# A change to a kernel

A Trainium2 kernel in raw Bass. Each change is traced through the code before it is run; then its result is given, and at the end why.

## The inputs

From the reference program:

~~~python
D_MODEL = 1024
BATCH = 1
SEQ = 256
DEPTH = 2
GRID_W = 64
CTX_LEN = 256
EPS = 1e-6
HEAD_DIM = 64
ATT_HEADS = D_MODEL // 128
ATT_KV_HEADS = ATT_HEADS // 4
ATT_GROUP = ATT_HEADS // ATT_KV_HEADS
WINDOW = 128
BLOCK = 128
ROPE_THETA = 10000.0
ATT_W = ATT_HEADS * HEAD_DIM
KV_W = ATT_KV_HEADS * HEAD_DIM
GLA_HEADS = D_MODEL // 256
GLA_DK = 64
GLA_DV = 64
GLA_LOWRANK = 16
GLA_TAU = 16.0
GLA_CHUNK = 64
GLA_KW = GLA_HEADS * GLA_DK
GLA_VW = GLA_HEADS * GLA_DV
CONV_CH = D_MODEL // 4
CONV_K = 3
MIX_W = ATT_W + GLA_VW + CONV_CH
IN_SIZES = (ATT_W, KV_W, KV_W, GLA_KW, GLA_KW, GLA_VW, GLA_VW, GLA_VW, GLA_LOWRANK, GLA_LOWRANK, CONV_CH, CONV_CH, CONV_CH)
IN_W = ATT_W + 2 * KV_W + 2 * GLA_KW + 3 * GLA_VW + 2 * GLA_LOWRANK + 3 * CONV_CH
D_FF = ((8 * D_MODEL // 3 + 127) // 128) * 128
N_EXPERTS = 8
TOP_K = 2
D_FF_EXPERT = D_FF // 2
N_DENSE = (DEPTH + 1) // 2
N_MOE = DEPTH // 2
kernel_name = 'hybrid_parallel_heads_dit_block'
F32 = jnp.float32
def setup_inputs(seed: int = 0) -> dict:
    key = jax.random.key(seed)
    ks = jax.random.split(key, 24)
    D = D_MODEL
    nrm = lambda k, shape, s: jax.random.normal(k, shape, F32) * s
    return {
        'x': nrm(ks[0], (BATCH, SEQ, D), 1.0),
        'c': nrm(ks[1], (BATCH, D), 1.0),
        'ctx': nrm(ks[2], (BATCH, CTX_LEN, D), 1.0),
        'c_ctx': nrm(ks[3], (D,), 1.0),
        'w_mod': nrm(ks[4], (DEPTH, D, 6 * D), 0.5 * D ** -0.5),
        'b_mod': nrm(ks[5], (DEPTH, 6 * D), 0.02),
        'norm1_g': 1.0 + nrm(ks[6], (DEPTH, D), 0.05),
        'norm2_g': 1.0 + nrm(ks[7], (DEPTH, D), 0.05),
        'w_in': nrm(ks[8], (DEPTH, D, IN_W), D ** -0.5),
        'w_out': nrm(ks[9], (DEPTH, MIX_W, D), MIX_W ** -0.5),
        'attn_sink': nrm(ks[10], (DEPTH, ATT_HEADS), 0.5),
        'gla_w2_f': nrm(ks[11], (DEPTH, GLA_LOWRANK, GLA_KW), GLA_LOWRANK ** -0.5),
        'gla_b_f': nrm(ks[12], (DEPTH, GLA_KW), 0.5),
        'gla_w2_b': nrm(ks[13], (DEPTH, GLA_LOWRANK, GLA_KW), GLA_LOWRANK ** -0.5),
        'gla_b_b': nrm(ks[14], (DEPTH, GLA_KW), 0.5),
        'gla_norm_g': 1.0 + nrm(ks[15], (DEPTH, GLA_DV), 0.05),
        'conv_w': nrm(ks[16], (DEPTH, CONV_K, CONV_CH), CONV_K ** -0.5),
        'ffn_w_gu': nrm(ks[17], (N_DENSE, D, 2 * D_FF), D ** -0.5),
        'ffn_w_down': nrm(ks[18], (N_DENSE, D_FF, D), D_FF ** -0.5),
        'router_w': nrm(ks[19], (N_MOE, D, N_EXPERTS), D ** -0.5),
        'expert_w_gu': nrm(ks[20], (N_MOE, N_EXPERTS, D, 2 * D_FF_EXPERT), D ** -0.5),
        'expert_w_down': nrm(ks[21], (N_MOE, N_EXPERTS, D_FF_EXPERT, D), D_FF_EXPERT ** -0.5),
        'final_norm_g': 1.0 + nrm(ks[22], (D,), 0.05),
    }
def setup_inputs(seed=0):
    import zlib
    import numpy as np
    out = dict(_drawn_inputs(seed))
    spreads = {}
    factors = {'attn_sink': 27.296, 'gla_norm_g': 3.801}
    for name, (base, spread) in spreads.items():
        noise = np.random.default_rng([zlib.crc32(name.encode()), seed]).standard_normal(out[name].shape)
        drawn = base * np.exp(spread * noise) if base else spread * noise
        out[name] = __import__('jax').numpy.asarray(drawn.astype(out[name].dtype))
    for name, factor in factors.items():
        out[name] = (out[name] * factor).astype(out[name].dtype)
    return out
~~~

## The kernel

This version passes the check below. Parts that the changes do not touch are left out, as marked.

~~~python
from contextlib import ExitStack
import numpy as np
import concourse.bass as bass
from concourse import mybir
F32 = mybir.dt.float32
F32R = mybir.dt.float32r
I32 = mybir.dt.int32
U32 = mybir.dt.uint32
ALU = mybir.AluOpType
ACT = mybir.ActivationFunctionType
AX = mybir.AxisListType
P = 128
D = 1024
KT = D // P
CTX, LAT = 256, 256
T = CTX + LAT
# ... lines 17 to 19 left out
HEADS, HD = 8, 64
AT = HEADS * HD // P
CH = 64
# ... lines 23 to 27 left out
NE = 8
MODT = 6 * D // P
# ... lines 30 to 37 left out
def build(nc, d, out):
    ctx = ExitStack()
    with ctx:
        def sb(name, shape, dt=F32, stack=ctx):
            return stack.enter_context(nc.sbuf_tensor(name, shape, dt))
# ... lines 43 to 45 left out
        xT = sb("xT", [P, KT, T])
        ident = sb("ident", [P, P])
# ... lines 48 to 54 left out
        iota = sb("iota", [P, NE])
# ... lines 56 to 67 left out
        router = sb("router", [P, KT, NE])
        mod = sb("mod", [P, LAYERS, 2 * MODT])
# ... lines 70 to 83 left out
        logits = sb("logits", [P, 2, NE])
        top = sb("top", [P, 2, 8])
        topi = sb("topi", [P, 2, 8], U32)
# ... lines 87 to 92 stand in the diff
        region.close()
        gtt = sb("gtt", [P, 2, GT, T])
        gqp = sb("gqp", [P, 2, GT, T])
# ... lines 96 to 98 left out
        region = ExitStack()
# ... lines 100 to 102 left out
        region.close()
        region = ExitStack()
        htm = sb("htm", [P, 2, D], F32, region)
# ... lines 106 to 128 stand in the diff
        lk = sb("lk", [P, GT, T], F32, region)
        lq = sb("lq", [P, GT, T], F32, region)
# ... lines 131 to 134 left out
        cx = sb("cx", [P, 2, 2, LAT + 2], F32, region)
# ... lines 136 to 145 left out
        region = ExitStack()
        outT = sb("outT", [P, KT, LAT], F32, region)
# ... lines 148 to 155 left out
        ps = ctx.enter_context(nc.psum_tensor("ps", [P, 8, 512], F32))
        def sem(name):
            return ctx.enter_context(nc.semaphore(name))
# ... lines 159 to 205 left out
        mixlo = sems("mixlo", LAYERS)
# ... lines 207 to 219 left out
        alo_ready = sems("alo_ready", LAYERS)
# ... lines 221 to 231 left out
        moe_const = sem("moe_const")
        sel_ready = sem("sel_ready")
        pos_done = sem("pos_done")
        passes_ready = sem("passes_ready")
        htm_done = sem("htm_done")
        htm_out = sem("htm_out")
        pair_ready = sem("pair_ready")
# ... lines 239 to 251 stand in the diff
        act_order = sem("act_order")
        dve_order = sem("dve_order")
        def pairs(n0, n1):
            return [("mod", n // (MODT // 2), n % (MODT // 2) * 2 + h) for n in range(n0, n1) for h in range(2)]
# ... lines 256 to 274 left out
        weights0 = [p for p, unit in enumerate(stream0) if unit[0] != "mod"]
# ... lines 276 to 318 left out
        def _(sp):
# ... lines 320 to 347 left out
            sp.wait_ge(passes_ready, 1)
# ... lines 349 to 400 left out
        def att_tiles(l):
            return [2, 3] if l else [2, 3, 0, 1]
# ... lines 403 to 409 left out
        def _(pe):
# ... lines 411 to 503 left out
            def gla(l):
                reads = list(gla_reads(l))
                n_u = n_at = n_o = 0
                for dr in range(2):
# ... lines 508 to 524 left out
                    for step, t in enumerate(gla_tiles(dr)):
# ... lines 526 to 529 left out
                        for c in range(2):
                            for h in range(4):
                                p, hh = h // 2, h % 2
                                mm = nc.tensor.matmul(
# ... lines 534 to 543 left out
                        for p in range(GT):
                            mm = nc.tensor.matmul(ps[:, n_at % 2, 2 * p * P:2 * (p + 1) * P],
# ... lines 546 to 564 left out
                        for ci, c in enumerate(gla_chunks(dr)):
                            for h in range(4):
                                p, hh = h // 2, h % 2
                                o0 = h * P + hh * CH
                                mm = nc.tensor.matmul(
# ... lines 570 to 573 left out
                        mm.then_inc(o_done[l], 1)
                        n_o += 1
                pe.wait_ge(o_out[l], n_o)
                for j in range(AT + 1):
                    src = aq[:, j, CTX:T] if j < AT else ak[:, CTX:T]
                    mm = nc.tensor.matmul(ps[:, j // 2, (j % 2) * LAT:(j % 2) * LAT + LAT], rot[:, :], src,
                                          start=True, stop=True)
                mm.then_inc(rot_done[l], 1)
# ... lines 582 to 585 left out
                for f in range(GT):
                    for n, t in enumerate(reads):
                        mm = nc.tensor.transpose(ps[:, 4 + f, t * P:(t + 1) * P],
                                                 gb[:, n // 2, (n % 2) * 256 + f * P:(n % 2) * 256 + (f + 1) * P],
                                                 ident[:, :])
                    mm.then_inc(yT_done[l], 1)
            def attention(l):
# ... lines 593 to 604 left out
                def turn(i):
                    if i == 1:
                        pe.wait_ge(mixlo[l], GT)
# ... lines 608 to 610 left out
                    for k in range(keys(i)):
                        mm = nc.tensor.transpose(ps[:, 3 + i % 2, k * P:(k + 1) * P],
                                                 prob[:, i % 3, k * P:(k + 1) * P], ident[:, :])
                    mm.then_inc(pT_done[l], 1)
                def pv(i):
                    n, h = i // HEADS, i % HEADS
                    pe.wait_ge(pT_out[l], i + 1)
                    if h == 0 and n >= 2:
                        pe.wait_ge(alo_ready[l], n - 1)
                    kv = CH * (h % 2)
                    for k in range(keys(i)):
                        mm = nc.tensor.matmul(ps[kv:kv + HD, 5 + n % 2, h // 2 * P:(h // 2 + 1) * P],
                                              vt[:, k, kv:kv + HD], probT[:, i % 2, k * P:(k + 1) * P],
                                              start=(k == 0), stop=(k == keys(i) - 1))
                    mm.then_inc(pv_done[l], 1)
# ... lines 626 to 636 left out
            def out_projection(l):
# ... lines 638 to 640 left out
                pe.wait_ge(mixlo[l], 4)
                pe.wait_ge(p_ready[l], HEADS * n_att)
                def attended(k):
                    if k < AT:
                        pe.wait_ge(alo_ready[l], n_att)
# ... lines 646 to 656 left out
            def ffn(l, v0, blocks):
                c0 = q_col(l)
                with pe.Fori(0, blocks) as i:
# ... lines 660 to 669 left out
                    for m in range(KT):
# ... lines 671 to 674 left out
                        if m >= 2:
                            pe.wait_ge(down_out[l], i * KT + m)
# ... lines 677 to 701 stand in the diff
                    pe.wait_ge(flo_ready[1], i * FJ + (j - 1))
# ... lines 703 to 708 stand in the diff
                with pe.Fori(0, n_pass) as i:
                    pe.wait_ge(hs_ready, i + 1)
                    for j in range(FJ):
                        for half in range(2):
# ... lines 713 to 716 left out
                            for kk in range(4):
# ... lines 718 to 720 left out
                                nc.tensor.matmul(o, hs_hi[:, k, :], wl, start=False, stop=False)
                                mm = nc.tensor.matmul(o, hs_lo[:, k, :], wh, start=False, stop=(k == KT - 1))
# ... lines 723 to 735 stand in the diff
                        s = v % H
                        for j, c, n, w in pieces[u]:
# ... lines 738 to 743 left out
                            mm = nc.tensor.matmul(o, elo[:, j, :], whi[:, s, w:w + n], start=False,
                                                  stop=(j == FJ - 1), skip_group_check=True)
                        mm.then_inc(split_used, 1)
# ... lines 747 to 756 stand in the diff
                    norm_sum(0, 2 * n - 4)
                    norm_sum(0, 2 * n - 3)
# ... lines 759 to 771 left out
            for k in range(KT):
                pe.wait_ge(hlo_done, KT * 3 + k + 1)
                for part in (hhi, hlo):
                    mm = nc.tensor.matmul(ps[0:NE, 7, 0:LAT], router[:, k, :], part[:, k, CTX:T].bitcast(F32),
                                          start=(k == 0 and part is hhi), stop=(k == KT - 1 and part is hlo))
            mm.then_inc(lgT_done, 1)
            for t in range(2):
                for k in range(KT):
                    for part in (hhi, hlo):
                        mm = nc.tensor.matmul(ps[:, 2 * t + k // 4, (k % 4) * P:(k % 4 + 1) * P],
                                              part[:, k, CTX + t * P:CTX + (t + 1) * P].bitcast(F32), ident[:, :],
                                              start=(part is hhi), stop=(part is hlo))
                mm.then_inc(htm_done, 1)
                if t == 0:
                    pe.wait_ge(lgT_out, 1)
                    for n in range(2):
                        mm = nc.tensor.transpose(ps[:, 7, n * NE:(n + 1) * NE], lgT[:, n * P:(n + 1) * P],
                                                 ident[0:NE, 0:NE])
                    mm.then_inc(lg_done, 1)
            pe.wait_ge(sel_ready, 1)
            pe.wait_ge(moe_const, 32)
# ... lines 793 to 798 left out
            pe.wait_ge(htm_out, 2)
# ... lines 800 to 803 left out
        def _(act):
            done = [0]
            def then(ins):
                done[0] += 1
                ins.then_inc(act_order, 1)
                act.wait_ge(act_order, done[0])
            act.dma_start(c_raw[:, :], d["c"]).then_inc(c_in, 16)
            act.dma_start(ident[:, :], d["ident"]).then_inc(ident_in, 16)
            act.dma_start(xT[:, :, :], d["x"]).then_inc(x_in, 16)
            def hi(v):
                split_hi(act, v, cols_of(v))
            def mod_rows(n):
                if n % 2:
# ... lines 817 to 820 left out
                    nc.scalar.activation(modrow[:, g % 2, :], ps[:, 7, :], ACT.Copy).then_inc(modrow_out, 1)
            def norm_squares(n, k):
# ... lines 823 to 826 left out
                nc.scalar.activation(sq[:, k % 2, c0:T], xT[:, k, c0:T], ACT.Square).then_inc(sq_ready, 1)
# ... lines 828 to 832 left out
            def norm_hi(n):
                c0 = first_col(n)
                for k in range(KT):
                    act.wait_ge(hf_ready, KT * n + k + 1)
                    nc.scalar.activation(hhi[:, k, c0:T], hf[:, k % 2, c0:T], ACT.Copy).then_inc(hhi_done, 1)
# ... lines 838 to 899 left out
            def gla(l):
                reads = list(gla_reads(l))
                n_o = 0
                for dr in range(2):
# ... lines 904 to 906 left out
                    for p in range(GT):
# ... lines 908 to 910 left out
                        for c in range(2):
                            rows = slice(c * CH, (c + 1) * CH)
                            ins = nc.scalar.activation(gkt[rows, :, c, p * P:(p + 1) * P],
                                                       ps[rows, 4 * dr + p, :].rearrange("p (t n) -> p t n", t=NTT),
                                                       ACT.Copy)
                        ins.then_inc(kt_out[l], 1)
# ... lines 917 to 919 left out
                    for step, t in enumerate(gla_tiles(dr)):
                        if l == 0:
                            mod_rows(PAIR_GLA + NTT * dr + step)
                        if t in reads:
                            act.wait_ge(o_done[l], n_o + 1)
                            nc.scalar.activation(
                                go[:, t, 256 * dr:256 * dr + 256].rearrange("p (g b n) -> p g b n", b=2, n=CH),
                                ps[:, 2 + n_o % 2, :].rearrange("p (g b n) -> p g b n", g=2, n=CH)[:, :, ::3, :],
                                ACT.Copy).then_inc(o_out[l], 1)
# ... lines 929 to 946 left out
            def attention(l):
# ... lines 948 to 957 left out
                for i in range(n_items + 4):
# ... lines 959 to 970 left out
                    if 2 <= i < n_items + 2:
# ... lines 972 to 975 left out
                        nc.scalar.activation(probT[:, j % 2, 0:keys(j) * P], ps[:, 3 + j % 2, 0:keys(j) * P],
                                             ACT.Copy).then_inc(pT_out[l], 1)
# ... lines 978 to 988 left out
            def ffn(l, v0, blocks):
                c0 = q_col(l)
                with act.Fori(0, blocks) as i:
                    for r in range(BLOCK):
# ... lines 993 to 999 left out
                        if r < 2 * FJ and r % 2 == 1:
                            act.wait_ge(fh_ready[l], i * FJ + (j + 1))
                            nc.scalar.activation(fhi[:, j, c0:T], hf[:, j % 2, c0:T], ACT.Copy
# ... lines 1003 to 1006 left out
            def slots_hi(i):
                act.wait_ge(gather_done, i + 1)
                nc.scalar.activation(hs_hi[:, :, :].rearrange("p k n -> p (k n)"),
                                     ps[:, 6:8, :].rearrange("p b n -> p (b n)"), ACT.Copy).then_inc(hs_half, 1)
            def act_hi(i, j):
                act.wait_ge(aT_done, i * FJ + (j + 1))
# ... lines 1013 to 1020 stand in the diff
                with act.Fori(0, n_pass) as i:
                    for r in range(BLOCK):
                        j = r // 2
                        if r < 2 * FJ and r % 2 == 1:
                            act.wait_ge(split_used, i * BLOCK + (v0 + r + 1))
                            if j >= 2:
                                act.wait_ge(fh_ready[1], i * FJ + (j - 1))
                            nc.scalar.activation(esg[:, j % 2, :], ps[:, j % 2, 0:P], ACT.Silu
                                                 ).then_inc(sg_ready[1], 1)
# ... lines 1030 to 1045 stand in the diff
            act.wait_ge(init_done, 1)
            for n in range(START_PAIRS):
                mod_rows(n)
# ... lines 1049 to 1067 left out
            act.wait_ge(mixlo[1], 4)
            act.wait_ge(alo_ready[1], len(att_tiles(1)))
            for dst, name in ((slots, "slots"), (before, "before")):
                act.dma_start(dst[:], d[name]).then_inc(moe_const, 16)
            out_projection(1)
            act.wait_ge(lgT_done, 1)
            nc.scalar.activation(lgT[:, :], ps[0:NE, 7, 0:LAT], ACT.Copy).then_inc(lgT_out, 1)
            for t in range(2):
# ... lines 1076 to 1081 stand in the diff
            for k in range(KT):
                norm_squares(4, k)
            norm_scale(4)
        @block.gpsimd
        def _(pool):
# ... lines 1087 to 1092 left out
            def ffn(l, blocks):
                c0 = q_col(l)
                with pool.Fori(0, blocks) as i:
                    for j in range(FJ):
# ... lines 1097 to 1102 stand in the diff
                    rows = slice(CH * (1 - n), CH * (2 - n))
                    for buf in (gqp[rows, n, :, :], gqb[rows, n, :, :], gkt[rows, :, n, :]):
                        ins = nc.gpsimd.memset(buf, 0.0)
                ins.then_inc(zeroed[l], 1)
                pool.wait_ge(y_ready[l], 1)
                for n in range(2):
                    ins = nc.gpsimd.memset(akz[CH * (1 - n):CH * (2 - n), n, :], 0.0)
                ins.then_inc(zeroed[l], 1)
            for name, dst in CONSTS(locals_=dict(
                    rot=rot, cos=cos, sin=sin, amask=amask, gmask=gmask, reset=reset, iota=iota, b_mod=b_mod,
# ... lines 1113 to 1115 left out
            norm_lo(0)
            zeros(0)
            norm_lo(1)
            ffn(0, 2)
# ... lines 1120 to 1125 stand in the diff
            done = [0]
            def then(ins):
                done[0] += 1
                ins.then_inc(dve_order, 1)
                dve.wait_ge(dve_order, done[0])
# ... lines 1131 to 1133 left out
            def mods_in(n):
                for g in range(taken[0], n):
                    l, m = g // (MODT // 4), g % (MODT // 4)
                    dve.wait_ge(modT_done, g + 1)
                    then(V.tensor_reduce(modsum[:, g % 2, :].rearrange("p (m j) -> p m j", j=2),
                                         ps[:, MOD_BANK(g), :].rearrange("p (m s n) -> p m n s", m=4, s=4
                                                                         )[:, :, 0:2, :], AX.X, ALU.add))
                    V.tensor_tensor(mod[:, l, 8 * m:8 * m + 8], modsum[:, g % 2, :], b_mod[:, l, 8 * m:8 * m + 8],
                                    ALU.add).then_inc(mod_out, 1)
# ... lines 1143 to 1146 left out
            def make_gain(l, which):
                m0 = 2 * (KT + 3 * KT * which)
                then(V.scalar_tensor_tensor(gain[:, l, which, :], mod[:, l, m0:m0 + 2 * KT], 1.0,
                                            norm_g[:, l, which, :], ALU.add, ALU.mult))
            def kinds_of(c0):
                return [(0, 0, CTX), (1, CTX, T)] if c0 == 0 else [(1, CTX, T)]
            def norm_apply(n):
# ... lines 1154 to 1156 left out
                for k in range(KT):
# ... lines 1158 to 1160 left out
                    for kind, a, b in kinds_of(c0):
                        sh = 2 * (3 * KT * which + k) + kind
                        ins = V.tensor_scalar(hf[:, k % 2, a:b], xn[:, k % 2, a:b],
                                              gain[:, l, which, 2 * k + kind:2 * k + kind + 1],
                                              mod[:, l, sh:sh + 1], ALU.mult, ALU.add)
                        if kind == 1:
                            ins.then_inc(hf_ready, 1)
            def projection(l):
                c0 = q_col(l)
                for n, (kind, _l, f) in enumerate(PROJ_STAGE[l]):
# ... lines 1171 to 1175 left out
                    if kind == "fm" and SX <= f < AQ:
# ... lines 1177 to 1182 left out
                        V.tensor_tensor(cx[:, g, s0:2, 1:LAT + 1],
                                        ps[:, f % 2, c0:T].rearrange("p (s n) -> p s n", n=LAT),
                                        s_c[:, g, c0:T].rearrange("p (s n) -> p s n", n=LAT),
                                        ALU.mult).then_inc(cx_out[l], 1)
# ... lines 1187 to 1203 left out
            def logits_min(l, dr):
                for p in range(GT):
                    dve.wait_ge(abs_done[l], 2 * dr + p + 1)
                    ins = V.tensor_scalar(gt2[dr][:, p, :], ps[:, 2 + 2 * dr + p, :], gla_b[:, l, dr, p:p + 1], 0.0,
                                          ALU.add, ALU.min)
                    if p == GT - 1 and dr:
                        ins.then_inc(z_out[l], 1)
# ... lines 1211 to 1238 left out
            def queries(l, dr, dst):
                c0 = q_col(l)
                for n in range(2):
                    rows = slice(CH * n, CH * (n + 1))
                    ins = V.scalar_tensor_tensor(dst[rows, n, :, c0:T], gt1[dr][rows, :, c0:T], HD ** -0.5,
# ... lines 1244 to 1267 left out
            def gla(l):
# ... lines 1269 to 1271 left out
                for dr in range(2):
# ... lines 1273 to 1283 left out
                    for step, t in enumerate(gla_tiles(dr)):
# ... lines 1285 to 1295 left out
                        for ci, c in enumerate(gla_chunks(dr)):
                            for p in range(GT):
                                col = p * NCH + 2 * t + c
                                ins = V.scalar_tensor_tensor(
# ... lines 1300 to 1323 left out
                V.tensor_tensor(yv, o4[:, :, 0:256], o4[:, :, 256:512], ALU.add).then_inc(y_ready[l], 1)
            def attention(l):
# ... lines 1326 to 1339 left out
                for kv in range(2):
                    rows = slice(kv * HD, (kv + 1) * HD)
                    V.tensor_tensor(akz[rows, kv, CTX:T], rt1[rows, 0:LAT], rt2[rows, 0:LAT], ALU.add)
                    ins = V.tensor_copy(akz[rows, kv, 0:CTX], ak[rows, 0:CTX])
                ins.then_inc(akz_ready[l], 1)
                c0 = q_col(l)
                for f in range(GT):
                    dve.wait_ge(mixhi[l], f + 1)
                    V.scalar_tensor_tensor(hlo[:, AT + f, c0:T], ps[:, 4 + f, c0:T], gla_g[:, l:l + 1],
                                           hhi[:, AT + f, c0:T].bitcast(F32), ALU.mult, ALU.subtract
                                           ).then_inc(mixlo[l], 1)
                for f in range(2):
                    dve.wait_ge(mixhi[l], GT + f + 1)
                    V.tensor_tensor(hlo[:, AT + GT + f, c0:T], s_b[:, f, c0:T],
                                    hhi[:, AT + GT + f, c0:T].bitcast(F32), ALU.subtract).then_inc(mixlo[l], 1)
                def keys(i):
                    return 4 if tiles[i // HEADS] >= 2 else 2
                def tail(n):
                    dve.wait_ge(ahi_ready[l], n + 1)
                    t = tiles[n]
                    V.tensor_tensor(hlo[:, 0:AT, t * P:(t + 1) * P],
                                    ps[:, 5 + n % 2, :].rearrange("p (j n) -> p j n", j=AT),
                                    hhi[:, 0:AT, t * P:(t + 1) * P].bitcast(F32), ALU.subtract
                                    ).then_inc(alo_ready[l], 1)
                for i in range(n_items + 4):
                    if i >= 11 and i % 8 == 3:
                        tail((i - 11) // 8)
                    if i < n_items:
# ... lines 1368 to 1373 left out
                        V.tensor_scalar(negm[:, i:i + 1], mx[:, i:i + 1], -(HD ** -0.5), negsink[:, l, h:h + 1],
                                        ALU.mult, ALU.min).then_inc(negm_ready[l], 1)
                    if 1 <= i <= n_items:
# ... lines 1377 to 1380 left out
                        V.tensor_scalar(prob[:, j % 3, 0:keys(j) * P], prob[:, j % 3, 0:keys(j) * P],
                                        rden[:, j:j + 1], None, ALU.mult).then_inc(pn_ready[l], 1)
                    if l == 0 and 1 <= i <= n_items and i % 2 == 0:
                        mod_step(PAIR_ATT + i // 2 - 1)
            def out_projection(l):
# ... lines 1386 to 1393 left out
                for m in range(KT):
                    dve.wait_ge(split_used, v0 + m + 1)
                    for kind, a, b in kinds_of(c0):
                        g = 2 * (2 * KT + m) + kind
                        ins = V.scalar_tensor_tensor(xT[:, m, a:b], ps[:, m % 2, a:b], mod[:, l, g:g + 1],
                                                     xT[:, m, a:b], ALU.mult, ALU.add)
                        if kind == 1:
                            ins.then_inc(x_mixed[l], 1)
                    lo(v0 + m + H)
                norm_apply(2 * l + 1)
            def ffn(l, v0, blocks):
                c0 = q_col(l)
                dve.sem_inc(down_out[l], 1)
                with dve.Fori(0, blocks) as i:
                    for r in range(BLOCK):
                        if r < 2 * FJ and r % 2 == 1:
# ... lines 1410 to 1414 left out
                            V.tensor_tensor(hf[:, j % 2, c0:T], ps[:, 2 + j % 2, c0:T], sg[:, j % 2, c0:T],
                                            ALU.mult).then_inc(fh_ready[l], 1)
                        if r >= 2 * FJ:
                            m = r - 2 * FJ
                            dve.wait_ge(split_used, i * BLOCK + (v0 + r + 1))
                            for kind, a, b in kinds_of(c0):
                                g = 2 * (5 * KT + m) + kind
                                ins = V.scalar_tensor_tensor(xT[:, m, a:b], ps[:, 4 + m % 2, a:b],
                                                             mod[:, l, g:g + 1], xT[:, m, a:b],
                                                             ALU.mult, ALU.add)
                            ins.then_inc(down_out[l], 1)
# ... lines 1426 to 1431 stand in the diff
                                          ALU.is_equal)
                ins.then_inc(pair_ready, 1)
# ... lines 1434 to 1438 left out
                                ).then_inc(hs_ready, 1)
            def act_lo(i, j):
# ... lines 1441 to 1455 stand in the diff
                        j = r // 2
                        if r < 2 * FJ and r % 2 == 1:
                            dve.wait_ge(sg_ready[1], i * FJ + (j + 1))
                            if j >= 2:
                                dve.wait_ge(aT_done, i * FJ + (j - 1))
                            V.tensor_tensor(eact[:, j % 2, :], esg[:, j % 2, :], ps[:, j % 2, P:2 * P], ALU.mult
                                            ).then_inc(fh_ready[1], 1)
# ... lines 1463 to 1483 stand in the diff
            dve.wait_ge(const_in, 16 * N_CONST)
            then(V.tensor_scalar(negsink[:, :, :], sink[:, :, :], -1.0, None, ALU.mult))
# ... lines 1486 to 1500 left out
            norm_apply(2)
            projection(1)
# ... lines 1503 to 1511 stand in the diff
            for t in range(2):
                then(V.max(top[:, t, :], logits[:, t, :]))
                then(V.max_index(topi[:, t, :], top[:, t, :], logits[:, t, :]))
            then(V.tensor_copy(topf[:, :, :], topi[:, :, :]))
            V.tensor_tensor(gate2[:, :, 0:1], top[:, :, 1:2], top[:, :, 0:1], ALU.subtract).then_inc(topd_ready, 1)
            for t in range(2):
                then(V.tensor_scalar(sel0[:, t, :], iota[:, :], topf[:, t, 0:1], None, ALU.is_equal))
                then(V.tensor_scalar(sel[:, t, :], iota[:, :], topf[:, t, 1:2], None, ALU.is_equal))
            V.tensor_tensor(sel[:, :, :], sel[:, :, :], sel0[:, :, :], ALU.add).then_inc(sel_ready, 1)
            dve.wait_ge(sel_ready, 1)
            dve.wait_ge(tope_ready, 1)
            then(V.tensor_scalar(gate2[:, :, 2:3], gate2[:, :, 1:2], 1.0, None, ALU.add))
            then(V.reciprocal(gate2[:, :, 2:3], gate2[:, :, 2:3]))
# ... lines 1525 to 1541 stand in the diff
                then(V.tensor_scalar(posx[:, :, b * NE:(b + 1) * NE], sel0[:, :, :], -1.0 - P * b, None, ALU.add))
# ... lines 1543 to 1550 stand in the diff
                V.tensor_scalar(outT[:, k, :], xn[:, k % 2, CTX:T], final_g[:, k:k + 1], None,
                                ALU.mult).then_inc(out_ready, 1)
CONST_NAMES = ["b_mod", "norm_g", "sink", "rot", "cos", "sin", "amask", "gmask", "reset", "iota", "final_g",
# ... lines 1554 to 1557 left out
def _constants():
# ... lines 1559 to 1568 left out
    tok = np.arange(LAT)
    ang = np.concatenate([(tok // 64).astype(f32)[:, None] * inv, (tok % 64).astype(f32)[:, None] * inv], 1)
# ... lines 1571 to 1576 left out
    reset = np.broadcast_to((np.arange(T) % CH != 0).astype(f32), (P, T))
    return dict(slots=np.broadcast_to(np.arange(P, dtype=f32), (P, P)), before=(s < t).astype(f32),
                ident=np.eye(P, dtype=f32), rot=rot, cos=np.cos(ang), sin=np.sin(ang), amask=amask, gmask=gmask,
# ... lines 1580 to 1583 left out
def _layout(a):
# ... lines 1585 to 1596 left out
    pair = [h for j in range(AT) for h in (j, AT + j)]
# ... lines 1598 to 1647 left out
~~~

## The check

Each version is built for the chip and then run in the instruction-level simulator with its race detector on. The run must end, and the outputs must be finite and agree with the reference within bounds. A version can fail by a data race, a semaphore race, a deadlock, NaN or inf, wrong values, a read of memory that it has not written, or a refusal by the build. The simulator fills memory that was never written with NaN and refuses most reads of bytes that still belong to an earlier tile.

## Change 1, to the kernel above

~~~diff
--- before.py
+++ after.py
@@ -87,6 +87,8 @@
         topf = sb("topf", [P, 2, 8])
         gate2 = sb("gate2", [P, 2, 4])
         pick = sb("pick", [P, 2, 2, NE])
+        h_rows = nc.dram_tensor("h_rows", (2 * P, D), F32).ap()
+        y_rows = nc.dram_tensor("y_rows", (2 * NE * P, D), F32).ap()
         region = ExitStack()
         hhi = sb("hhi", [P, KT, T], F32R, region)
         hlo = sb("hlo", [P, KT, T], F32R, region)
@@ -106,23 +108,26 @@
         hs_hi = sb("hs_hi", [P, KT, P], F32R, region)
         hs_lo = sb("hs_lo", [P, KT, P], F32R, region)
         pair_in = sb("pair_in", [P, 2, P], F32, region)
-        pair_w = sb("pair_w", [P, 2, P], F32, region)
-        scat = sb("scat", [P, LAT], F32, region)
+        xg = sb("xg", [P, D], F32, region)
+        tok = sb("tok", [P, 2], F32, region)
+        slot_tok = sb("slot_tok", [P, 1], U32, region)
+        slot_at = sb("slot_at", [P, 2, 2], U32, region)
+        slot_f = sb("slot_f", [P, 4, 2, 2], F32, region)
+        wdiag = sb("wdiag", [P, 2, 2, P], F32, region)
+        back = sb("back", [P, 2, 2, D], F32, region)
         esg = sb("esg", [P, 2, P], F32, region)
         eact = sb("eact", [P, 2, P], F32, region)
         ehi = sb("ehi", [P, FJ, P], F32R, region)
         elo = sb("elo", [P, FJ, P], F32R, region)
         ys = sb("ys", [P, D], F32, region)
-        yacc = sb("yacc", [P, KT, LAT], F32, region)
         slots = sb("slots", [P, P], F32, region)
         before = sb("before", [P, P], F32, region)
         lgT = sb("lgT", [NE, LAT], F32, region)
         sel = sb("sel", [P, 2, NE], F32, region)
         sel0 = sb("sel0", [P, 2, NE], F32, region)
         posx = sb("posx", [P, 2, 2 * NE + 1], F32, region)
-        pickx = sb("pickx", [P, 2, 2 * NE], F32, region)
         count = sb("count", [P, 4], F32, region)
-        passes = sb("passes", [P, 2], I32, region)
+        passes = sb("passes", [P, 4], I32, region)
         region.close()
         region = ExitStack()
         la = sb("la", [CH, T], F32, region)
@@ -239,13 +244,18 @@
         gather_done = sem("gather_done")
         hs_half = sem("hs_half")
         hs_ready = sem("hs_ready")
-        pairw_ready = sem("pairw_ready")
-        scat_done = sem("scat_done")
-        scat_out = sem("scat_out")
+        tok_ready = sem("tok_ready")
+        tok_done = sem("tok_done")
+        slot_ready = sem("slot_ready")
+        rows_out = sem("rows_out")
+        xg_in = sem("xg_in")
+        ys_used = sem("ys_used")
+        at_ready = sem("at_ready")
+        back_in = sem("back_in")
+        diag_ready = sem("diag_ready")
         aT_done = sem("aT_done")
         ys_ready = sem("ys_ready")
-        sc_done = sem("sc_done")
-        y_added = sem("y_added")
+        sum_done = sem("sum_done")
         x_last = sem("x_last")
         out_ready = sem("out_ready")
         stored = sem("stored")
@@ -677,25 +687,28 @@
                         fm_tile(v, ps[:, 4 + m % 2, c0:T], lambda k: fhi[:, k, c0:T], lambda k: flo[:, k, c0:T],
                                 FJ, ready=(lambda k: pe.wait_ge(flo_ready[l], i * FJ + (k + 1))) if m == 0 else None
                                 ).then_inc(split_used, 1)
+            def slot_tokens(i):
+                pe.wait_ge(pair_ready, i + 1)
+                for t in range(2):
+                    mm = nc.tensor.matmul(ps[:, 6, 0:1], pair_in[:, t, :], tok[:, t:t + 1],
+                                          start=(t == 0), stop=(t == 1))
+                mm.then_inc(tok_done, 1)
             def gather(i):
-                pe.wait_ge(pair_ready, i + 1)
+                pe.wait_ge(xg_in, i * 16 + 16)
+                for k in range(KT):
+                    mm = nc.tensor.transpose(ps[:, 6 + k // 4, (k % 4) * P:(k % 4 + 1) * P],
+                                             xg[:, k * P:(k + 1) * P], ident[:, :])
+                mm.then_inc(gather_done, 1)
+            def rows_back():
+                pe.wait_ge(diag_ready, 4)
+                pe.wait_ge(back_in, 64)
                 for k in range(KT):
                     for t in range(2):
-                        mm = nc.tensor.matmul(ps[:, 6 + k // 4, (k % 4) * P:(k % 4 + 1) * P],
-                                              htm[:, t, k * P:(k + 1) * P], pair_in[:, t, :],
-                                              start=(t == 0), stop=(t == 1))
-                mm.then_inc(gather_done, 1)
-            def scatter(i, n):
-                if n == 0:
-                    pe.wait_ge(ys_ready, i + 1)
-                    pe.wait_ge(scat_out, i + 1)
-                if n >= 2:
-                    pe.wait_ge(y_added, i * 4 + (n - 1))
-                for f in range(2):
-                    mm = nc.tensor.matmul(ps[:, 6 + n % 2, f * LAT:(f + 1) * LAT],
-                                          ys[:, (2 * n + f) * P:(2 * n + f + 1) * P], scat[:, :],
-                                          start=True, stop=True)
-                mm.then_inc(sc_done, 1)
+                        for w in range(2):
+                            mm = nc.tensor.matmul(
+                                ps[:, k // 2, (k % 2) * LAT + t * P:(k % 2) * LAT + (t + 1) * P],
+                                back[:, t, w, k * P:(k + 1) * P], wdiag[:, t, w, :], start=(w == 0), stop=(w == 1))
+                    mm.then_inc(sum_done, 1)
             def turn_act(i, j):
                 pe.wait_ge(fh_ready[1], i * FJ + (j + 1))
                 if j >= 2:
@@ -703,6 +716,8 @@
                 nc.tensor.transpose(ps[:, 2 + j % 2, 0:P], eact[:, j % 2, :], ident[:, :]).then_inc(aT_done, 1)
             def experts():
                 v0 = V_FFN[1]
+                pe.wait_ge(tok_ready, 2)
+                slot_tokens(0)
                 gather(0)
                 pe.wait_ge(passes_ready, 1)
                 n_pass = pe.value_load(passes[0:1, 0:1], min_val=NE, max_val=2 * NE)
@@ -723,13 +738,8 @@
                             mm.then_inc(split_used, 1)
                         if j:
                             turn_act(i, j - 1)
-                        if 1 <= j <= 4:
-                            scatter(i, j - 1)
-                        if j == 6:
-                            pe.wait_ge(pairw_ready, i + 1)
-                            for t in range(2):
-                                mm = nc.tensor.transpose(ps[:, 6, t * P:(t + 1) * P], pair_w[:, t, :], ident[:, :])
-                            mm.then_inc(scat_done, 1)
+                        if j == 3:
+                            slot_tokens(i + 1)
                     for u in range(KT):
                         v = v0 + 2 * FJ + u
                         pe.wait_ge(lo_ready, i * BLOCK + (v + 1))
@@ -747,10 +757,8 @@
                         if u == 0:
                             turn_act(i, FJ - 1)
                         if u == 1:
-                            pe.wait_ge(scat_out, i + 2)
                             gather(i + 1)
-                for n in range(4):
-                    scatter(n_pass, n)
+                rows_back()
             for n in range(START_PAIRS):
                 mod_pair(n)
                 if 2 <= n < 2 + KT // 2:
@@ -1013,8 +1021,7 @@
                 nc.scalar.activation(ehi[:, j, :], ps[:, 2 + j % 2, 0:P], ACT.Copy).then_inc(fhi_ready[1], 1)
             def experts():
                 v0 = V_FFN[1]
-                act.sem_inc(ys_ready, 1)
-                act.sem_inc(scat_out, 1)
+                act.sem_inc(ys_used, 16)
                 slots_hi(0)
                 act.wait_ge(passes_ready, 1)
                 n_pass = act.value_load(passes[0:1, 0:1], min_val=NE, max_val=2 * NE)
@@ -1030,16 +1037,16 @@
                             if j:
                                 act_hi(i, j - 1)
                         split_hi(act, v0 + r + H, DUNIT if 2 * FJ <= r + H < BLOCK else UNIT, i)
-                        if r == 13:
-                            act.wait_ge(scat_done, i + 1)
-                            nc.scalar.activation(scat[:, :], ps[:, 6, 0:LAT], ACT.Copy).then_inc(scat_out, 1)
                         if r == 2 * FJ:
                             act_hi(i, FJ - 1)
                         if r == 2 * FJ + 1:
                             slots_hi(i + 1)
                     act.wait_ge(split_used, i * BLOCK + (v0 + BLOCK))
+                    act.wait_ge(ys_used, i * 16 + 16)
                     nc.scalar.activation(ys[:, :], ps[:, 4:6, :].rearrange("p b n -> p (b n)"), ACT.Copy
                                          ).then_inc(ys_ready, 1)
+                    act.wait_ge(ys_ready, i + 1)
+                    act.dma_start(y_rows[bass.ds(i * P, P), :], ys[:, :]).then_inc(ys_used, 16)
             act.wait_ge(c_in, 16)
             nc.scalar.activation(c_act[:, :, :], c_raw[:, :].rearrange("p (k j) -> p k j", j=2), ACT.Silu
                                  ).then_inc(c_done, 1)
@@ -1076,6 +1083,8 @@
                 act.wait_ge(htm_done, t + 1)
                 nc.scalar.activation(htm[:, t, :], ps[:, 2 * t:2 * t + 2, :].rearrange("p b n -> p (b n)"), ACT.Copy
                                      ).then_inc(htm_out, 1)
+                act.wait_ge(htm_out, t + 1)
+                act.dma_start(h_rows[t * P:(t + 1) * P, :], htm[:, t, :]).then_inc(rows_out, 16)
             act.wait_ge(topd_ready, 1)
             nc.scalar.activation(gate2[:, :, 1:2], gate2[:, :, 0:1], ACT.Exp).then_inc(tope_ready, 1)
             experts()
@@ -1097,6 +1106,25 @@
                         pool.wait_ge(fhi_ready[l], i * FJ + (j + 1))
                         nc.gpsimd.tensor_tensor(flo[:, j, c0:T], hf[:, j % 2, c0:T], fhi[:, j, c0:T].bitcast(F32),
                                                 ALU.subtract).then_inc(flo_ready[l], 1)
+            def experts():
+                with_rows = bass.IndirectOffsetOnAxis(slot_tok[:, 0:1], 0)
+                def fetch(count):
+                    pool.wait_ge(rows_out, 32)
+                    pool.wait_ge(slot_ready, count)
+                    nc.gpsimd.indirect_dma_start(xg[:, :], None, h_rows[:, :], with_rows).then_inc(xg_in, 16)
+                fetch(1)
+                pool.wait_ge(passes_ready, 1)
+                n_end = pool.value_load(passes[0:1, 2:3], min_val=NE + 2, max_val=2 * NE + 2)
+                n_stored = pool.value_load(passes[0:1, 3:4], min_val=16 * (NE + 1), max_val=16 * (2 * NE + 1))
+                with pool.Fori(2, n_end) as n:
+                    fetch(n)
+                pool.wait_ge(at_ready, 1)
+                pool.wait_ge(ys_used, n_stored)
+                for t in range(2):
+                    for w in range(2):
+                        nc.gpsimd.indirect_dma_start(back[:, t, w, :], None, y_rows[:, :],
+                                                     bass.IndirectOffsetOnAxis(slot_at[:, t, w:w + 1], 0)
+                                                     ).then_inc(back_in, 16)
             def zeros(l):
                 projected(pool, l)
                 for n in range(2):
@@ -1120,6 +1148,7 @@
             norm_lo(2)
             zeros(1)
             norm_lo(3)
+            experts()
         @block.vector
         def _(dve):
             V = nc.vector
@@ -1426,6 +1455,22 @@
                         b = v0 + r + H
                         cols = DUNIT if 2 * FJ <= r + H < BLOCK else UNIT
                         split_lo(dve, b, cols, i)
+            def rows_of_tokens():
+                f = slot_f
+                then(V.tensor_tensor(pick[:, :, :, :], pick[:, :, :, :],
+                                     sel0[:, :, :].rearrange("p t (o e) -> p t o e", o=1
+                                                             ).broadcast_to([P, 2, 2, NE]), ALU.mult))
+                then(V.tensor_reduce(f[:, 0, :, :], pick[:, :, :, :], AX.X, ALU.add))
+                then(V.tensor_scalar(f[:, 1, :, :], f[:, 0, :, :], P + 0.5, float((NE - 1) * P),
+                                     ALU.is_gt, ALU.mult))
+                then(V.scalar_tensor_tensor(f[:, 2, :, :], topf[:, :, 0:2], float(P), f[:, 0, :, :],
+                                            ALU.mult, ALU.add))
+                then(V.scalar_tensor_tensor(f[:, 3, :, :], f[:, 2, :, :], -1.0, f[:, 1, :, :], ALU.add, ALU.add))
+                V.tensor_copy(slot_at[:, :, :], f[:, 3, :, :]).then_inc(at_ready, 1)
+                for t in range(2):
+                    for w in range(2):
+                        V.tensor_scalar(wdiag[:, t, w, :], ident[:, :], gate2[:, t, 2 + w:3 + w], None, ALU.mult
+                                        ).then_inc(diag_ready, 1)
             def pair(i):
                 for t in range(2):
                     ins = V.tensor_scalar(pair_in[:, t, :], slots[:, :], posx[:, t, bass.ds(i, 1)], None,
@@ -1441,15 +1486,16 @@
                 dve.wait_ge(fhi_ready[1], i * FJ + (j + 1))
                 V.tensor_tensor(elo[:, j, :], ps[:, 2 + j % 2, 0:P], ehi[:, j, :].bitcast(F32), ALU.subtract
                                 ).then_inc(flo_ready[1], 1)
-            def add(i, n):
-                dve.wait_ge(sc_done, i * 4 + (n + 1))
-                y = yacc[:, 2 * n:2 * n + 2, :].rearrange("p f n -> p (f n)")
-                V.tensor_tensor(y, y, ps[:, 6 + n % 2, :], ALU.add).then_inc(y_added, 1)
+            def slots_of(i):
+                dve.wait_ge(tok_done, i + 1)
+                V.tensor_copy(slot_tok[:, 0:1], ps[:, 6, 0:1]).then_inc(slot_ready, 1)
             def experts():
                 v0 = V_FFN[1]
                 dve.wait_ge(moe_const, 32)
                 pair(0)
+                slots_of(0)
                 slots_lo(0)
+                rows_of_tokens()
                 n_pass = dve.value_load(passes[0:1, 0:1], min_val=NE, max_val=2 * NE)
                 with dve.Fori(0, n_pass) as i:
                     for r in range(BLOCK):
@@ -1463,21 +1509,14 @@
                             if j:
                                 act_lo(i, j - 1)
                         split_lo(dve, v0 + r + H, DUNIT if 2 * FJ <= r + H < BLOCK else UNIT, i)
-                        if r in (3, 5, 7, 9):
-                            add(i, (r - 3) // 2)
+                        if r == 3:
+                            pair(i + 1)
                         if r == 9:
-                            for t in range(2):
-                                ins = V.tensor_scalar(pair_w[:, t, :], slots[:, :], posx[:, t, bass.ds(i, 1)],
-                                                      pickx[:, t, bass.ds(i, 1)], ALU.is_equal, ALU.mult)
-                            ins.then_inc(pairw_ready, 1)
-                            pair(i + 1)
+                            slots_of(i + 1)
                         if r == 2 * FJ:
                             act_lo(i, FJ - 1)
                         if r == 2 * FJ + 1:
                             slots_lo(i + 1)
-                for n in range(4):
-                    add(n_pass, n)
-                dve.wait_ge(y_added, n_pass * 4 + 4)
             then(V.memset(ps[:, 7, :], 0.0))
             then(V.memset(ones[:, :], 1.0))
             V.memset(epsc[:, :], EPS).then_inc(init_done, 1)
@@ -1503,9 +1542,11 @@
             gla(1)
             attention(1)
             out_projection(1)
-            then(V.memset(yacc[:, :, :], 0.0))
-            then(V.memset(ys[:, :], 0.0))
-            then(V.memset(scat[:, :], 0.0))
+            dve.wait_ge(moe_const, 32)
+            then(V.tensor_reduce(slot_f[:, 0, 0, 0:1], before[:, :], AX.X, ALU.add))
+            for t in range(2):
+                V.tensor_scalar(tok[:, t:t + 1], slot_f[:, 0, 0, 0:1], -1.0, float(P - 1 + t * P), ALU.mult, ALU.add
+                                ).then_inc(tok_ready, 1)
             then(V.memset(posx[:, :, :], -1.0))
             dve.wait_ge(lg_done, 1)
             then(V.tensor_copy(logits[:, :, :], ps[:, 7, 0:2 * NE].rearrange("p (t e) -> p t e", t=2)))
@@ -1525,17 +1566,15 @@
             then(V.tensor_tensor(gate2[:, :, 3:4], gate2[:, :, 1:2], gate2[:, :, 2:3], ALU.mult))
             for t in range(2):
                 for w in range(2):
-                    then(V.tensor_scalar(pick[:, t, w, :], iota[:, :], topf[:, t, w:w + 1],
-                                         gate2[:, t, 2 + w:3 + w], ALU.is_equal, ALU.mult))
-                for b in range(2):
-                    then(V.tensor_tensor(pickx[:, t, b * NE:(b + 1) * NE], pick[:, t, 0, :], pick[:, t, 1, :],
-                                         ALU.add))
+                    then(V.tensor_scalar(pick[:, t, w, :], iota[:, :], topf[:, t, w:w + 1], None, ALU.is_equal))
             dve.wait_ge(pos_done, 1)
             then(V.tensor_reduce(count[:, 0:1], ps[:, 6, 2 * NE:3 * NE], AX.X, ALU.max))
             then(V.tensor_scalar(count[:, 1:2], count[:, 0:1], P + 0.5, 1.0, ALU.is_gt, ALU.add))
             then(V.tensor_scalar(count[:, 2:3], count[:, 1:2], float(NE), None, ALU.mult))
             then(V.tensor_copy(passes[:, 0:1], count[:, 2:3]))
-            V.tensor_copy(passes[:, 1:2], count[:, 1:2]).then_inc(passes_ready, 1)
+            then(V.tensor_copy(passes[:, 1:2], count[:, 1:2]))
+            then(V.tensor_scalar(passes[:, 2:3], count[:, 2:3], 2.0, None, ALU.add))
+            V.tensor_scalar(passes[:, 3:4], count[:, 2:3], 16.0, 16.0, ALU.mult, ALU.add).then_inc(passes_ready, 1)
             then(V.scalar_tensor_tensor(sel0[:, :, :], ps[:, 6, 0:2 * NE].rearrange("p (t e) -> p t e", t=2), 1.0,
                                         sel[:, :, :], ALU.add, ALU.mult))
             for b in range(2):
@@ -1543,8 +1582,9 @@
             experts()
             for m in range(KT):
                 g = 2 * (5 * KT + m) + 1
-                V.scalar_tensor_tensor(xT[:, m, CTX:T], yacc[:, m, :], mod[:, 1, g:g + 1], xT[:, m, CTX:T],
-                                       ALU.mult, ALU.add).then_inc(x_last, 1)
+                dve.wait_ge(sum_done, m + 1)
+                V.scalar_tensor_tensor(xT[:, m, CTX:T], ps[:, m // 2, (m % 2) * LAT:(m % 2 + 1) * LAT],
+                                       mod[:, 1, g:g + 1], xT[:, m, CTX:T], ALU.mult, ALU.add).then_inc(x_last, 1)
             dve.wait_ge(rs_ready, 4 + 1)
             for k in range(KT):
                 then(V.tensor_tensor(xn[:, k % 2, CTX:T], xT[:, k, CTX:T], rs[:, CTX:T], ALU.mult))
~~~

### Trace

1. The hunks, in order.
- Two DRAM tensors are added, `h_rows` (256, 1024) and `y_rows` (2048, 1024).
- The expert region drops `pair_w`, `scat`, `yacc`, `pickx`. It adds `xg`, `tok`, `slot_tok`, `slot_at`, `slot_f`, `wdiag`, `back`. `passes` widens to 4 columns.
- Semaphores: `tok_ready`, `tok_done`, `slot_ready`, `rows_out`, `xg_in`, `ys_used`, `at_ready`, `back_in`, `diag_ready`, `sum_done` replace five old ones.
- PE: `slot_tokens` writes `ps[:, 6, 0:1]`; `gather` transposes `xg` into banks 6-7; `rows_back` writes banks 0-3. `scatter` and the `scat_out` wait go.
- ACT: `ys_used` is seeded with 16; `ys` is stored to `y_rows`, and `htm` to `h_rows`.
- Pool: new `experts` with indirect gathers into `xg` and `back`.
- DVE: `rows_of_tokens`, `slots_of`, `tok`; `pair(i + 1)` moves from r == 9 to r == 3; the last loop reads banks 0-3 after `sum_done`.

2. Space. Per partition the region gains `xg` 4096, `wdiag` 2048, `back` 16384 and under 100 bytes of small tiles. It loses 1024 + 1024 + 8192 + 128. The net growth is about 12 KiB. The other allocations are left out, so the total cannot be formed.

3. Token values. `before[p, t] = (p < t)` sums to 127 - p along a row, so `tok[:, t] = p + 128t`. The reduce follows `wait_ge(moe_const, 32)` and is closed by `then`. `slot_tokens` gives each slot its token number, or 0 for an empty slot. Row 0 of `h_rows` is written, so empty slots read finite data. After the last pass, i + 1 = 8 or 16 selects a `posx` column that holds negative values or -1 (for 8 passes no count exceeds 128), and every slot maps to row 0.

4. Result rows. `sel0` becomes (position + 1)·sel. Position 0 at expert 3: f0 = 1, f2 = 385, f3 = 384 = 3·128 + 0. Position 128 at expert 3: f0 = 129 > 128.5, f1 = 896, f3 = 384 + 129 - 1 + 896 = 1408 = (8 + 3)·128 + 0, the row of pass 11. The largest value is 7·128 + 255 + 896 = 2047, inside 2048 rows. Rows from 1024 up are addressed only with 16 passes, when they are stored.

5. Counts for n_pass = 8. `slot_ready` reaches 9. Pool runs `fetch(1)`, then `Fori(2, 10)`, so n = 2..9: nine fetches, `xg_in` ends at 144. The last `gather(8)` waits 8·16 + 16 = 144. `ys_used` is 16 + 8·16 = 144 = `passes[3]`. The bounds NE + 2 = 10 and 16·9 = 144 agree. `rows_out` 32 and `back_in` 64 are full counts. Each `xg_in` and `ys_used` DMA is alone in flight, as steps 6 and 8 show.

6. Is `xg` overwritten while `gather(i)` reads it? `fetch(i + 2)` waits `slot_ready >= i + 2`, which follows `tok_done >= i + 2`, which `slot_tokens(i + 1)` posts on the PE after `gather(i)`. On DVE, `slots_lo(i)` also precedes `slots_of(i + 1)` and stands behind `gather_done` through `hs_half`. That order holds. `slot_tok` is rewritten by `slots_of(i + 1)` only after `gather(i)` passed `xg_in`, so the earlier fetch had ended. `gather(i + 1)` writes bank 6 after `xg_in`, hence after the read in `slots_of(i + 1)`.

7. Is `pair_in` rewritten early? `pair(i + 1)` at r == 3 follows `slots_of(i)`, whose `tok_done` wait covers the matmul that read it. Inside the loop `slot_tokens(i + 1)` writes bank 6 after `wait_ge(hs_ready, i + 1)`, so both readers of the gathered rows are done. Can j == 3 deadlock? `pair(i + 1)` needs only `sg_ready` for j = 1, which ACT posts after the PE's earlier j = 1 matmuls. `slots_of` at r == 9 needs j = 3 and 4, and the gather comes at u == 1. No cycle forms.

8. `ys`. Trip 0 waits `ys_used >= 16` (seeded), copies, waits `ys_ready >= 1` (no longer seeded), and stores rows 0..127. Trip 1 waits 32, the end of that store; trip 7 waits 128 and stores rows 896..1023. The Pool reads `y_rows` after 144. The chain is complete.

9. `slot_tokens(0)` against earlier readers of bank 6. DVE reads `ps[:, 6, 2 * NE:3 * NE]` and `ps[:, 6, 0:2 * NE]` under `then`, before `pair(0)` posts `pair_ready`. The matmul waits on that post, which settles it.

10. The new `passes` lines. `count[:, 2:3]` is closed by `then`. The increment on `passes_ready` sits on the write of column 3, and columns 0-2 are waited by `then`. An int32 output from fp32 values 10 and 144 is exact. The DVE's own `value_load` of column 0 follows several `then` waits.

11. `rows_of_tokens`. Every step runs under `then`. `pick` is written in place from `pick` and a broadcast `sel0`. The later `then` writes of `slot_f[:, 0]` follow the `tok` reads with many waits between. `wdiag` reads `gate2[:, t, 2:4]`, written under `then`.

12. `rows_back` against earlier users of banks 0-3. It waits `back_in >= 64`, behind the last store, behind `split_used` of the final down projection, whose operands `ehi`/`elo` came from the last reads of banks 0-3. Those reads are therefore over. Each group has `start=(w == 0)` and closes before the next opens, so cleared bits lose nothing.

13. `rows_back` against the new DVE loop. k = 0 writes bank 0 columns 0:256 and posts `sum_done` = 1. k = 1 writes bank 0 columns 256:512 at once: no wait stands between k trips. DVE m = 0 waits only `sum_done >= 1` and reads `ps[:, 0, 0:LAT]`. Is that read ordered with the four k = 1 matmuls? `x_last` is not waited by the PE inside `rows_back`, and the DVE does not wait for 2. So a VectorE read and TensorE writes meet in bank 0 on all four quadrants. The same holds for m = 2 with k = 3 (bank 1), m = 4 with k = 5, and m = 6 with k = 7 (bank 3). The Trainium skill, "PSUM — Partial Sum Buffer", states that two engines on one bank and quadrant collide even at disjoint columns, and that guarding must be by bank, not by address. The DVE is already idle at that wait, so the overlap is likely in time as well as unordered. The removed `scatter` wrote a whole bank before each increment and waited `y_added`; that guard is gone.

14. Build. Indirect DMAs issue from GpSimd with matching dtypes and touch no PSUM. Each DVE instruction has at most one PSUM input. How the builder treats the one-column fp32 matmul and a register-offset DRAM destination is not printed.

15. Weighing. Counts, indices and the `xg`, `ys`, `pair_in` chains close. The bank conflict of step 13 is unordered on every schedule and comes near the end of the run. A refusal for space or for an operand would come earlier, but no printed line shows one. The forecast is a PSUM bank conflict between `rows_back` and the `sum_done` reads.

Verdict before the run: it fails with a data race (chance of passing: 17 in 100).

### Result

The version failed with a data race.

~~~text
PsumBankConflict: PSUM bank conflict (core 0): DVE READ(ps) and the earlier PE WRITE(ps) both use PSUM bank 0, partitions 0-31, and nothing orders them: the earlier instruction is PE instruction #7143 and engine DVE is only synchronized with PE instructions through #7139.
Prior Instruction I-5832 :  PE Matmult out=[dt.float32@ps_set+384:[[4096, 128], [1, 128]]] in=[dt.float32@wdiag_set+384:[[512, 128], [1, 128]], dt.float32@back_set+3200:[[4096, 128], [1, 128]]] start_tensor_calc=False stop_tensor_calc=True tile_size=(128, 128) tile_position=(0, 0)  update:S[sum_done]++1
Current Instruction I-9577 : DVE TensorScalarPtr wait:S[sum_done]>=1 out=[dt.float32@xT_set+256:[[4096, 128], [1, 256]]] in=[dt.float32@ps_set:[[4096, 128], [1, 256]], dt.float32@mod_set+177:[[192, 128], [1, 1]], dt.float32@xT_set+256:[[4096, 128], [1, 256]]] op0=AluOpType.mult reverse0=False op1=AluOpType.add reverse1=False apply_transpose=False is_tensor_scalar_addr=False is_scalar_tensor_tensor=True is_tensor_tensor_scan=False negate_second_output=False  update:S[x_last]++1
~~~

## Trying a fix

Step 13 found this. The PE write at `ps_set+384`, reading `back_set+3200`, is the last k = 1 matmul (t = 1, w = 1). The DVE read at `ps_set`, waiting `sum_done>=1`, is m = 0. The wait must cover both k of bank m // 2, for every even m.

~~~diff
--- before.py
+++ after.py
@@ -1583,5 +1583,5 @@
             for m in range(KT):
                 g = 2 * (5 * KT + m) + 1
-                dve.wait_ge(sum_done, m + 1)
+                dve.wait_ge(sum_done, 2 * (m // 2) + 2)
                 V.scalar_tensor_tensor(xT[:, m, CTX:T], ps[:, m // 2, (m % 2) * LAT:(m % 2 + 1) * LAT],
                                        mod[:, 1, g:g + 1], xT[:, m, CTX:T], ALU.mult, ALU.add).then_inc(x_last, 1)
~~~

The waits become 2, 2, 4, 4, 6, 6, 8, 8, so each read follows all matmuls into its bank, and later matmuls use other banks. `rows_back` posts eight increments with no wait between them, and the DVE work behind its `diag_ready` and `back_in` waits comes before the DVE's `sum_done` waits, so no deadlock arises. The failing read sits at the end, after gathers and passes had run. What remains is the bank of the final `norm_sum`, whose lines are left out, and the output values; both are moderate risks. Chance of passing: 87 in 100.

The patched version passed the check.

The passing run confirms the cause for bank 0; the same gap in banks 1 to 3 had no run of its own. The outputs agree and the final `norm_sum` met no conflict, in the simulator only; the patched version was not run on a chip. The patch cures the fault and gives up only the overlap of an even m's read with the next k's matmuls. Posting `sum_done` once per finished bank, with matching waits, would serve too.

## Why change 1 failed

The rule is in the Trainium skill, "PSUM — Partial Sum Buffer": two engines may not use one bank and quadrant at once, even at disjoint columns. Before the change, `scatter` filled a whole bank before `sc_done` and waited `y_added` before reusing it. By that page a chip would be harmed too wherever the read and the writes overlap in time: overlapping accesses raise `PSUM_COLLISION`, and colliding reads mostly return wrong data.

The trace in hindsight. Step 13 decided it. Step 11 overstates: not every step of `rows_of_tokens` runs under `then`, since the copy into `slot_at` and the four `wdiag` writes post `at_ready` and `diag_ready` instead; the inputs that the DVE itself wrote are closed by `then`, and no fault showed. Step 7 says too much with "only": before `pair(i + 1)` at r == 3 the DVE also passes `act_lo(i, 0)`, which waits on `fhi_ready[1]`, and `split_lo`. The first hangs on `turn_act(i, 0)`, which the PE issues at j == 1; the body of `split_lo` is left out. The finding of no deadlock holds. The failure came in the simulator, so the build doubts of steps 2 and 14 (space, the one-column matmul, the register-offset DRAM destination) are settled: the kernel built. Step 6 rested on the left-out body of `slots_lo` for its `hs_half` claim, and step 12 on left-out waits of the down projection; the patched version passed with those lines as they were. The trace named no second fault, and the passing run shows none.

To carry over. When a change packs several matmul groups into one PSUM bank and another engine reads the results piece by piece, check that the increment the reader waits on follows the last write into that bank and quadrant, not just into the columns it reads, or that the writer waits for the read to end before its next write there.
